# A change to a kernel

A Trainium2 kernel in Tile. Each change is traced through the code before it is run; then its result is given, and at the end why.

## The inputs

From the reference program:

~~~python
D_MODEL = 1024
BATCH = 1
SEQ = 256
DEPTH = 1
CHUNK = 64
MIX_WIDTH = D_MODEL
RET_WIDTH = MIX_WIDTH // 2
RWKV_WIDTH = MIX_WIDTH - RET_WIDTH
RET_HEADS = 4
RET_HEAD_DIM = RET_WIDTH // RET_HEADS
RWKV_HEAD_DIM = 64
RWKV_HEADS = RWKV_WIDTH // RWKV_HEAD_DIM
DECAY_LORA = 64
AAA_LORA = 64
GATE_LORA = 128
RWKV_COLS = 3 * RWKV_WIDTH + DECAY_LORA + AAA_LORA + GATE_LORA
IN_COLS = 4 * RET_WIDTH + RWKV_COLS
N_GROUPS = 4
EXPERTS_PER_GROUP = 8
N_EXPERTS = N_GROUPS * EXPERTS_PER_GROUP
TOP_K = 2
D_EXPERT = 512
MOE_BLOCK = 128
ROPE_BASE = 10000.0
NORM_EPS = 1e-6
RET_GN_EPS = 1e-5
RWKV_GN_EPS = 64e-5
HEAD_DIM = 64
MOBA_HEADS = 8
MOBA_WIDTH = MOBA_HEADS * HEAD_DIM
MOBA_BLOCK = 256
MOBA_TOPK = 3
MOBA_Q_CHUNK = 16
DIFF_HEADS = 4
DIFF_QK_DIM = HEAD_DIM
DIFF_V_DIM = 2 * HEAD_DIM
DIFF_WIDTH = DIFF_HEADS * DIFF_V_DIM
MIX_WIDTH_2 = MOBA_WIDTH + DIFF_WIDTH
IN_COLS_2 = sum(IN_SPLITS)
ATTN_Q_BLOCK = 128
ROPE_THETA = 10000.0
EPS = 1e-6
NEG_INF = -1e30
def setup_inputs(seed=0):
    out = dict(first_inputs(seed))
    for name, value in second_inputs(seed + 1).items():
        if name != "x":
            out[name + "_2"] = value
    return out
def setup_inputs(seed=0):
    import zlib
    import numpy as np
    out = dict(_drawn_inputs(seed))
    spreads = {}
    factors = {'ret_gn_gain': 2.711,
     'rwkv_k_k': 4.481,
     'b_route_group': 3.996,
     'attn_norm_2': 4.662,
     'q_norm_moba_2': 8.0,
     'k_norm_moba_2': 8.0,
     'q_norm_diff_2': 8.0,
     'k_norm_diff_2': 8.0,
     'lambda_q1_2': 3.144,
     'lambda_k2_2': 8.0,
     'moba_out_gain_2': 181.793,
     'diff_out_gain_2': 200.0,
     'ffn_norm_2': 174.021}
    for name, (base, spread) in spreads.items():
        noise = np.random.default_rng([zlib.crc32(name.encode()), seed]).standard_normal(out[name].shape)
        drawn = base * np.exp(spread * noise) if base else spread * noise
        out[name] = __import__('jax').numpy.asarray(drawn.astype(out[name].dtype))
    for name, factor in factors.items():
        out[name] = (out[name] * factor).astype(out[name].dtype)
    return out
~~~

## The kernel

This version passes the check below. Parts that the changes do not touch are left out, as marked.

~~~python
from collections import deque
from contextlib import ExitStack
from itertools import chain, repeat
import numpy as np
import concourse.bass as bass
import concourse.tile as tile
from concourse import mybir
F32 = mybir.dt.float32
F32R = mybir.dt.float32r
F16 = mybir.dt.float16
I32 = mybir.dt.int32
U32 = mybir.dt.uint32
AF = mybir.ActivationFunctionType
OP = mybir.AluOpType
AX = mybir.AxisListType
PSUM = bass.MemoryType.PSUM
DRAM = bass.MemoryType.DRAM
S, D = 256, 1024
RET_EPS, RWKV_EPS, EPS = 1e-5, 64e-5, 1e-6
E_HALF = 0.6065306597126334
LAM0 = 0.8 - 0.6
C_ORDER = (4, 0, 1, 3, 2, 5)
# ... lines 23 to 45 left out
    cols, at = [], {}
# ... lines 47 to 49 left out
        at[k] = (n, v.shape[1])
# ... lines 51 to 73 left out
CST_KEPT = 256
FM_ORDER = [(12, 13), (4, 0), (8, 5), (9, 1), (2, 10), (11, 6), (7, 3)]
WARM = (8, 0, 4, 0, 0, 5, 14, 2)
MR = 16
PLACES = (0, 1, 2, 3, 4, 5, 9, 6, 7, 8, 10, 11, 12)
ROUTE_LAG = 7
RAW, LOP = 4, 3
OUT_ORDER = (4, 6, 7, 5, 3, 0, 1, 2)
A_ORDER = (0, 1, 2, 3, 7, 4, 5, 6, 8, 9, 10)
GATE = 2.0 ** 15
D_PACE = 1.25
VEC = {}
def layout(x):
# ... lines 87 to 89 left out
    def tm(w, n=512):
        K, N = w.shape
        return w.reshape(K // 512, 4, 128, N // n, n).transpose(3, 0, 2, 1, 4).reshape(-1, 128, 4 * n)
    def fm(w, tiles):
        K, N = w.shape
        w = w.reshape(8, 128, N // 128, 128).transpose(2, 1, 0, 3)
        return np.stack([np.stack([w[i] for i in t], 1).reshape(128, 2048) for t in tiles])
# ... lines 97 to 102 left out
    def vec(name, v):
        nonlocal n
        v = v.reshape(-1, 128).T
        VEC[name] = (n, v.shape[1])
        cols.append(v)
        n += v.shape[1]
# ... lines 109 to 137 left out
class K:
    def __init__(self, ctx, tc, ins, out, dbg=None):
        self.ctx, self.tc, self.nc, self.i, self.out, self.dbg = ctx, tc, tc.nc, ins, out, dbg or {}
        self.n = 0
        self.pe = 0.0
        self.ps = ctx.enter_context(tc.tile_pool(name="ps", bufs=8, space=PSUM))
        self.cp = ctx.enter_context(tc.tile_pool(name="cp", bufs=1))
        self.hip = ctx.enter_context(tc.tile_pool(name="hip", bufs=4))
        self.raw = ctx.enter_context(tc.tile_pool(name="raw", bufs=RAW))
        self.lop = ctx.enter_context(tc.tile_pool(name="lop", bufs=LOP))
        self.hx = ExitStack()
        self.early = ExitStack()
    def t(self, pool, shape, dt=F32, tag=None, **k):
        self.n += 1
        return pool.tile(list(shape), dt, name=f"{tag or 't'}{self.n}", tag=tag or f"t{self.n}", **k)
    def bank(self, shape=(128, 512), dt=F32):
        return self.t(self.ps, shape, dt, tag="b")
    def dump(self, name, ap):
        if name in self.dbg:
            self.nc.sync.dma_start(self.dbg[name], ap)
    def unit(self, pool, dt=F32):
        return self.t(pool, [128, 1024], dt, tag="u")
    def ahead(self, srcs, depth=RAW):
# ... lines 161 to 163 left out
        def load():
            s = next(srcs, None)
            if s is not None:
                if callable(s):
                    loaded.append(s)
                    return
                loaded.append(self.unit(self.raw))
                nc.sync.dma_start(loaded[-1], s)
        def high():
            if loaded:
                r = loaded.popleft()
                r = r() if callable(r) else r
                hi = self.unit(self.hip, F32R)
                nc.scalar.activation(hi, r, AF.Copy)
                first.append((hi, r))
        def low():
            if first:
                hi, r = first.popleft()
                lo = self.unit(self.lop, F32R)
                nc.vector.tensor_tensor(lo, r, hi.bitcast(F32), OP.subtract)
                parts.append((hi, lo))
                load()
        for _ in range(depth):
# ... lines 187 to 201 left out
    def halves(chunks):
        for c in chunks:
            for j in range(2):
                yield c[:, j * 1024:j * 1024 + 1024]
    def mm(self, out, l, r, start=True, stop=True, **k):
        n = 1
        for x in r.shape[1:]:
            n *= x
        m = 1
        for x in l.shape[1:]:
            m *= x
        self.pe += (max(n, 64) / 2.4e3 * (1 if l.dtype != F32 else 4) + 0.01) * (1 if m > 64 else 0.5)
        self.nc.tensor.matmul(out, l, r, start=start, stop=stop, **k)
    def warm(self, n, x=None):
        if n:
            b = self.bank([128, 128])
            x = self.ident if x is None else x
            for _ in range(n):
                self.nc.tensor.matmul(b, x, x, start=True, stop=True)
    def tr(self, out, x):
        self.pe += 0.06
        self.nc.tensor.transpose(out, x, self.ident)
    def interleave(self, gens):
        wait = [0.0] * len(gens)
        live = dict(enumerate(gens))
        cond = {}
        while live:
            for n in list(cond):
                if cond[n]():
                    del cond[n]
                    wait[n] = self.pe
            ready = [n for n in live if n not in cond and wait[n] <= self.pe]
            if not ready:
                n = min((n for n in live if n not in cond), key=lambda n: wait[n])
                self.pe = max(self.pe, wait[n])
                ready = [n]
# ... lines 238 to 247 left out
    def mm3(self, out, lh, rh, start, stop):
        mm = self.mm
        mm(out, lh[0], rh[0], start=start, stop=False)
        mm(out, lh[0], rh[1], start=False, stop=False)
        mm(out, lh[1], rh[0], start=False, stop=stop)
    def c(self, name, a=None, b=None):
        o, n = CAT[name]
        return self.cst[:, o:o + n] if o < CST_KEPT else self.cst2[:, o - CST_KEPT:o - CST_KEPT + n]
    def v(self, name, j=0):
        o, n = VEC[name]
        return self.vec[:, o + j:o + j + 1]
    def setup(self):
        nc, i = self.nc, self.i
        self.cst = self.t(self.cp, [128, CST_KEPT], F32, "cst")
        self.h = self.t(self.hx.enter_context(self.tc.tile_pool(name="hx", bufs=1)), [128, 2, D], F32, "h")
        p = self.early.enter_context(self.tc.tile_pool(name="cp2", bufs=1))
# ... lines 264 to 281 left out
    def rstd(self, pool, ss, n, width, eps, bufs=2, tag="rs_r"):
        nc = self.nc
        m = self.t(pool, [128, width], F32, "rs_m", bufs=2)
        nc.gpsimd.tensor_scalar(m, ss, 1.0 / n if isinstance(n, (int, float)) else n, eps, op0=OP.mult, op1=OP.add)
        r = self.t(pool, [128, width], F32, tag, bufs=bufs)
        nc.gpsimd.tensor_tensor(r, m, self.mhalf[:, :width], OP.pow)
        return r
    def row_rstd(self, pool, x, scr, tag="rs_r"):
        ss = self.t(pool, [128, 1], F32, "ss", bufs=2)
        self.nc.scalar.activation(scr, x, AF.Square, accum_out=ss)
        return self.rstd(pool, ss, D, 1, EPS, tag=tag)
    def scaled(self, b, outs):
        for n, (hi, lo, g) in enumerate(outs):
            self.nc.scalar.activation(hi, b[:, n], AF.Copy, scale=g)
        for n, (hi, lo, g) in enumerate(outs):
            self.nc.vector.scalar_tensor_tensor(lo, b[:, n], g, hi.bitcast(F32), op0=OP.mult, op1=OP.subtract)
    def transposed(self, xs, gain, hi, lo, ws, warm=0):
        next(ws)
        for k2 in range(4):
            p = self.bank([128, 2, S])
            for j in range(2):
                for t in range(2):
                    k = 2 * k2 + j
                    self.tr(p[:, j, t * 128:t * 128 + 128], xs[t][:, k * 128:k * 128 + 128])
            self.scaled(p, [(hi[:, 2 * k2 + j], lo[:, 2 * k2 + j], self.v(gain, 2 * k2 + j)) for j in range(2)])
            if k2 != 2:
                next(ws)
        self.warm(warm)
    def phase_a(self):
        nc, tc, i = self.nc, self.tc, self.i
        with ExitStack() as cx:
            early, even, self.bx = ExitStack(), ExitStack(), ExitStack()
            self.ap = {n: {"first": early, "even": even}.get(n, cx).enter_context(
                           tc.tile_pool(name=f"a_{n}", bufs=1, side="right" if n == "even" else "left"))
                       for n in ("even", "odd", "mid", "end", "xt", "tiny", "late", "first")}
            T = lambda pool, shape, tag, dt=F32, **k: self.t(self.ap[pool], shape, dt, tag, **k)
# ... lines 318 to 324 left out
            def out_weights():
                yield lambda: ("fm", 3) in self.done
                early.close()
                pw = cx.enter_context(tc.tile_pool(name="pw", bufs=1))
                for k in OUT_ORDER:
                    placed.append(self.t(pw, [128, D], F32, f"wo{k}_"))
                    nc.sync.dma_start(placed[-1], i["wO"][0, k])
            def first_experts():
                yield lambda: ("out", 2) in self.done
                even.close()
                self.places.extend(self.new_place(2 if not n else 1, "right") for n in range(2))
                self.once = ExitStack()
                self.prefetch(self.once.enter_context(tc.tile_pool(name="once", bufs=2, side="right", reuse_waits="tile")))
                for _ in range(2):
                    self.prefetch()
# ... lines 340 to 359 left out
        places = [self.new_place() for _ in PLACES]
        self.places.extendleft(places[n] for n in reversed(PLACES))
# ... lines 362 to 437 left out
    def feature_tile(self, xt, zs, j, parts):
        nc = self.nc
        T = lambda shape, tag, dt=F32, **k: self.t(self.ap["first"], shape, dt, tag, **k)
# ... lines 441 to 463 left out
    def rwkv_setup(self):
        nc = self.nc
        zs = {}
        E = lambda shape, tag, dt=F32, **k: self.t(self.ap["first"], shape, dt, tag, **k)
        for tag, shape, n in (("sg", [128, 4, 65], 2), ("tl", [128, 2, S], 1), ("bbd", [128, 4, 128], 1), ("kbd", [128, 4, 128], 1),
                              ("NB", [128, 4, 2, 128], 2), ("nka", [128, 4, 128], 1), ("nkr", [128, 4, 128], 2),
                              ("Z", [128, 4, 128], 2), ("Sb", [128, 3, 128], 2)):
# ... lines 471 to 476 left out
        o, _ = VEC["rwkv_w0"]
# ... lines 478 to 487 left out
    def rwkv(self, p, zs, lora, gup):
        nc = self.nc
        E = lambda shape, tag, dt=F32, **k: self.t(self.ap["first"], shape, dt, tag, **k)
        T = lambda shape, tag, dt=F32, **k: self.t(self.ap[("even", "odd")[p % 2]], shape, dt, tag, **k)
        L = lambda shape, tag, dt=F32, **k: self.t(self.ap["end"], shape, dt, tag, **k)
        mm = self.mm
# ... lines 494 to 499 left out
        NBUF = 2
# ... lines 501 to 528 left out
        nc.scalar.activation(gam, gt, AF.Exp, scale=-E_HALF)
# ... lines 530 to 532 left out
        nc.scalar.activation(e2, cs, AF.Exp, scale=-E_HALF)
        nc.scalar.activation(e3, cs, AF.Exp, scale=E_HALF)
# ... lines 535 to 538 left out
        nc.scalar.activation(sq, kp, AF.Square, scale=self.v("rwkv_k_k", p))
        kr = E([128, S], "kr")
        nc.vector.tensor_scalar(kr, kp, self.v("rwkv_k_k", p), None, op0=OP.mult)
        k2 = E([128, S], "k2")
        nc.vector.tensor_scalar(k2, av, 1.0, self.v("rwkv_k_a", p), op0=OP.subtract, op1=OP.mult)
        nc.vector.scalar_tensor_tensor(k2, k2, 1.0, kp, op0=OP.add, op1=OP.mult)
# ... lines 545 to 605 left out
        X = T([128, 4, 64], "X")
        XT = T([128, 4, 128], "XT")
# ... lines 608 to 635 left out
        UU = rhs
# ... lines 637 to 649 left out
        G = T([128, 3, 64], "G")
        Q = T([128, 4, 64], "X")
# ... lines 652 to 693 left out
    def mid(self, cs):
        m = self.t(self.ap["first"], [128, 4], F32, "mid", bufs=2)
        self.nc.vector.tensor_copy(m, cs[:, :, 32])
        return m[:, :, None].to_broadcast([128, 4, 65])
    def col_sums(self, out, terms):
        for n, (l, r, left) in enumerate(terms):
            for h in range(2):
                hs = slice(64 * h, 64 * h + 64)
                self.mm(out[hs], l[:, hs] if left else l, r if left else r[:, hs],
                                      start=n == 0, stop=n == len(terms) - 1, skip_group_check=True)
# ... lines 704 to 727 left out
        mm = self.mm
# ... lines 729 to 742 left out
    def ret_heads(self, rt, n):
        nc = self.nc
        T = lambda shape, tag, dt=F32, **k: self.t(self.ap["tiny"], shape, dt, tag, **k)
# ... lines 746 to 781 left out
    def new_place(self, parts=1, side="left"):
        self.n += 1
        return [self.bx.enter_context(self.tc.tile_pool(name=f"mr{self.n}_{j}", bufs=1, side=side, reuse_waits="tile")) for j in range(parts)]
    def place(self, dt=F32, parts=False):
        self.places.rotate(-1)
        while not parts and len(self.places[-1]) > 1:
            self.places.rotate(-1)
        ps = [self.t(p, [128, 2048 // len(self.places[-1])], dt, tag="u" if p is self.lop else "mr") for p in self.places[-1]]
        return ps if parts else ps[0]
    def prefetch(self, pool=None):
        if self.src:
            if pool:
                r = [self.unit(pool) for _ in range(2)]
            else:
                if self.lop in self.places[0] and len(self.src) < 20:
                    self.places.popleft()
                r = self.place(parts=True)
                if len(r) < 2 and len(self.src) < 7:
                    r = [r[0][:, 0:1024], r[0][:, 1024:2048]]
            s = self.src.pop(0)
            n = 2048 // len(r)
            for j, z in enumerate(r):
                self.nc.sync.dma_start(z, s[:, j * n:j * n + n])
            r = [z.rearrange("p (k f) -> p k f", f=512) for z in r]
            self.wq.append(lambda k: r[k * len(r) // 4][:, k % (4 // len(r))])
    def phase_b(self):
        nc, tc, i = self.nc, self.tc, self.i
        mm = self.mm
        cx = ExitStack()
        pb = cx.enter_context(tc.tile_pool(name="pb", bufs=1))
        T = lambda shape, tag, dt=F32, **k: self.t(pb, shape, dt, tag, **k)
        xsh, xsl = (self.mix[:, n].rearrange("p k t -> p (k t)").rearrange("p (t d) -> p t d", t=2) for n in range(2))
        ones = T([128, 128], "ones")
        nc.gpsimd.memset(ones, 1.0)
        g8 = T([128, 2, 8], "g8")
        nc.gpsimd.memset(g8, -3e38)
# ... lines 818 to 821 left out
        go = T([128, 2, 4], "go")
        em = T([128, 2, 8], "em")
        ei = T([128, 2, 8], "ei", U32)
        o1 = T([128, 2, 32], "o1")
        o2 = T([128, 2, 32], "o2")
        M = T([128, 2, 32], "M")
        slot = T([128, 2, 32], "slot")
        lps = [self.bank([128, 36]) for _ in range(2)]
        rs = []
        def turn(t):
            bs = [self.bank([128, 4, 128]) for _ in range(2)]
            for k in range(8):
                self.tr(bs[k // 4][:, k % 4], self.h[:, t, k * 128:k * 128 + 128])
            rs.append(self.row_rstd(pb, self.h[:, t], self.unit(self.raw)))
            xt = self.unit(self.lop).rearrange("p (k s) -> p k s", k=8)
            for n, b in enumerate(bs):
                if t:
                    nc.vector.tensor_copy(xt[:, 4 * n:4 * n + 4], b)
                else:
                    nc.scalar.activation(xt[:, 4 * n:4 * n + 4], b, AF.Copy)
            return xt
        def logits(t, xt):
            for k in range(8):
                mm(lps[t], xt[:, k], self.wr[:, k], start=k == 0, stop=k == 7)
        def split(t):
            xs = self.unit(self.lop)
            nc.scalar.activation(xs, self.h[:, t], AF.Copy, scale=rs[t])
            nc.scalar.activation(xsh[:, t], xs, AF.Copy)
            nc.gpsimd.tensor_tensor(xsl[:, t], xs, xsh[:, t].bitcast(F32), OP.subtract)
        def choose(t):
            group = lambda z: z.rearrange("p (g e) -> p g e", g=4)
# ... lines 853 to 864 left out
            yield
            nc.vector.max(em[:, t], sel)
            yield
            nc.vector.max_index(ei[:, t], em[:, t], sel)
            yield
            for o, n in ((o1, 0), (o2, 1)):
                nc.vector.tensor_tensor(o[:, t], iota[:, 0:32], ei[:, t, n:n + 1].to_broadcast([128, 32]), OP.is_equal)
            yield
            nc.vector.tensor_tensor(M[:, t], o1[:, t], o2[:, t], OP.add)
        def count(t):
            b = self.bank([128, 32])
            mm(b, self.c("utri"), M[:, t], start=True, stop=not t)
            if t:
                mm(b, ones, M[:, 0], start=False, stop=True)
            nc.vector.scalar_tensor_tensor(slot[:, t], b, 1.0, M[:, t], op0=OP.add, op1=OP.mult)
        def hot(dp, q, t):
            nc.vector.tensor_tensor(dp[:, t], iota[:, None, 1:65].to_broadcast([128, 4, 64]),
                                    slot[:, t, 4 * q:4 * q + 4, None].to_broadcast([128, 4, 64]), OP.is_equal)
        def gather(b, k2, dp, t, x, first, last):
            for j in range(2):
                k = 2 * k2 + j
                mm(b[:, j], x[:, t, k * 128:k * 128 + 128], dp[:, t].rearrange("p e s -> p (e s)"),
                   start=first and j == 0, stop=last and j == 1, skip_group_check=True)
        xts = [turn(t) for t in range(2)]
        for t in range(2):
            logits(t, xts[t])
        del xts
        for t in range(2):
            split(t)
        self.places.appendleft([self.lop, self.lop])
        self.prefetch()
        self.warm(WARM[2])
        cs = [choose(t) for t in range(2)]
        for _ in range(ROUTE_LAG):
            next(cs[0])
        while next(cs[0], 1) is None:
            next(cs[1])
        for _ in range(2):
            next(cs[1])
        count(0)
        next(cs[1], None)
        dp = T([128, 2, 4, 64], "dp", F32R)
        hot(dp, 0, 0)
        for _ in cs[1]:
            pass
        bs = [self.bank([128, 2, S]) for _ in range(4)]
        for k2 in range(4):
            gather(bs[k2], k2, dp, 0, xsh, True, False)
        count(1)
        hot(dp, 0, 1)
        for k2 in range(4):
            gather(bs[k2], k2, dp, 0, xsl, False, False)
        ge = T([128, 2, 4], "ge")
        nc.vector.tensor_tensor(ge, g8[:, :, 0:4], gm[:, :, 0:1].to_broadcast([128, 2, 4]), OP.subtract)
        nc.scalar.activation(ge, ge, AF.Exp)
        self.warm(WARM[3])
        self.fg = self.unit(self.lop)
        nc.gpsimd.dma_start(self.fg[0:1], i["fgain"])
        self.dump("slot", slot)
        pend = None
        for q in range(8):
            if q:
                dp = self.t(self.own if q % 2 else pb, [128, 2, 4, 64], F32R, "dp")
                for t in range(2):
                    hot(dp, q, t)
            if q == 1:
                bs = [self.bank(), self.bank()]
                for dh in range(2):
                    mm(bs[dh], ones[0:1], self.fg[0:1, dh * 512:dh * 512 + 512])
                for dh in range(2):
                    nc.scalar.activation(self.fg[:, dh * 512:dh * 512 + 512], bs[dh], AF.Copy)
            xg = [self.unit(self.raw).rearrange("p (k s) -> p k s", k=4) for _ in range(2)]
            for k2 in range(4):
                if q:
                    bs = {k2: self.bank([128, 2, S])}
                for n, (t, x) in enumerate([(t, x) for t in range(2) for x in (xsh, xsl)]):
                    if q or t:
                        gather(bs[k2], k2, dp, t, x, n == 0, n == 3)
                for j in range(2):
                    k = 2 * k2 + j
                    if q or k2 % 2 == 0:
                        nc.scalar.activation(xg[k // 4][:, k % 4], bs[k2][:, j], AF.Copy, scale=self.v("norm2_gain", k))
                    else:
                        nc.vector.tensor_scalar(xg[k // 4][:, k % 4], bs[k2][:, j], self.v("norm2_gain", k), None, op0=OP.mult)
            if q == 0:
                ct = self.bank([128, 32])
                for t in range(2):
                    mm(ct, ones, M[:, t], start=t == 0, stop=t == 1)
                W, cmi = self.b_weights(pb, em, ge, o1, o2, ct)
            for pr in range(2):
                up = self.b_up(pb, 2 * q + pr, pr, xg)
                next(up)
                if not pend:
                    self.once.close()
                    self.own = cx.enter_context(tc.tile_pool(name="own", bufs=1, side="right", reuse_waits="tile"))
                else:
                    self.b_combine(*pend)
                cw = self.b_slots(pb, 2 * q + pr, pr, dp, W)
                next(up, None)
                pend = self.b_down(pb, 2 * q + pr, cw)
        self.b_combine(*pend)
        self.ahead_c()
        self.b_rest(pb, cmi, slot, W, xsh, xsl)
        self.dump("hmoe", self.h)
        cx.close()
        self.bx.close()
    def b_weights(self, pb, em, ge, o1, o2, ct):
        nc = self.nc
        T = lambda shape, tag, dt=F32, **k: self.t(pb, shape, dt, tag, **k)
        bc = lambda x: x[:, :, None].to_broadcast([128, 2, 32])
        gs = T([128, 2], "gs2")
        W = T([128, 2, 32], "W")
        w2 = T([128, 2, 2], "w2")
        ee = T([128, 2], "ee")
        nc.vector.tensor_reduce(gs, ge, AX.X, OP.add)
        nc.vector.tensor_tensor(ee, em[:, :, 1], em[:, :, 0], OP.subtract)
        nc.scalar.activation(ee, ee, AF.Exp)
        nc.vector.scalar_tensor_tensor(w2[:, :, 0], ee, 1.0, gs, op0=OP.add, op1=OP.mult)
        nc.vector.reciprocal(w2[:, :, 0], w2[:, :, 0])
        nc.vector.tensor_tensor(w2[:, :, 1], w2[:, :, 0], ee, OP.mult)
        nc.vector.tensor_tensor(o1, o1, bc(w2[:, :, 0]), OP.mult)
        nc.vector.tensor_tensor(o2, o2, bc(w2[:, :, 1]), OP.mult)
        nc.vector.tensor_tensor(W, o1, o2, OP.add)
        cm = T([128, 1], "cm")
        nc.vector.tensor_reduce(cm, ct, AX.X, OP.max)
        cmi = T([128, 1], "cmi", I32)
        nc.vector.tensor_copy(cmi, cm)
        self.dump("W", W)
        return W, cmi
    def b_up(self, pb, pair, pr, xg):
        nc = self.nc
        T = lambda shape, tag, dt=F32, **k: self.t(pb, shape, dt, tag, **k)
        bs = []
        for w in range(2):
            b = self.bank()
            bs.append(b)
            for kh in range(2):
                ws = [self.wq.pop(0) for _ in range(2)]
                for j in range(4):
                    k = 4 * kh + j
                    for e in range(2):
                        self.mm(b[64 * e:64 * e + 64], xg[kh][:, j, pr * 128 + 64 * e:pr * 128 + 64 * e + 64], ws[e](j),
                                start=k == 0, stop=k == 7, skip_group_check=True)
                self.prefetch()
                self.prefetch()
            if not w:
                yield
        self.hh = self.t(self.own, [128, 512], F32, "hh")
        nc.scalar.activation(self.hh, bs[0], AF.Silu)
        nc.vector.tensor_tensor(self.hh, self.hh, bs[1], OP.mult)
    def b_slots(self, pb, pair, pr, dp, W):
        nc = self.nc
        T = lambda shape, tag, dt=F32, **k: self.t(pb, shape, dt, tag, **k)
        b = self.bank()
        ds = [dp[:, t, 2 * pr:2 * pr + 2].rearrange("p e s -> p (e s)").bitcast(F32) for t in range(2)]
        for t in range(2):
            self.tr(b[:, t * 128:t * 128 + 128], ds[t])
        for t in range(2):
            self.mm(b[:, 256:258], ds[t], W[:, t, 2 * pair:2 * pair + 2], start=t == 0, stop=t == 1)
        cb = self.t(self.own, [128, S], F32R, "cb", bufs=2)
        sw = T([128, 1], "sw", bufs=2)
        nc.scalar.activation(cb, b[:, 0:256], AF.Copy)
        for e in range(2):
            nc.vector.tensor_copy(sw[64 * e:64 * e + 64], b[64 * e:64 * e + 64, 256 + e:257 + e])
        return cb, sw
    def b_down(self, pb, pair, cw):
        nc = self.nc
        T = lambda shape, tag, dt=F32, **k: self.t(pb, shape, dt, tag, **k)
        cb, sw = cw
        b = self.bank([128, 4, 128])
        for f in range(4):
            self.tr(b[:, f], self.hh[:, f * 128:f * 128 + 128])
        hT = self.t(self.own, [128, 4, 128], F32, "hT")
        nc.scalar.activation(hT, b, AF.Copy)
        yh, yl = self.unit(self.hip, F32R), self.unit(self.hip, F32R)
        for dh in range(2):
            b = self.bank()
            ws = [self.wq.pop(0) for _ in range(2)]
            for f in range(4):
                for e in range(2):
                    self.mm(b[64 * e:64 * e + 64], hT[:, f, 64 * e:64 * e + 64], ws[e](f), start=f == 0, stop=f == 3,
                            skip_group_check=True)
            self.prefetch()
            self.prefetch()
            o = slice(dh * 512, dh * 512 + 512)
            nc.scalar.activation(yh[:, o], b, AF.Copy, scale=sw)
            nc.vector.scalar_tensor_tensor(yl[:, o], b, sw, yh[:, o].bitcast(F32), op0=OP.mult, op1=OP.subtract)
        return cb, yh, yl
    def b_combine(self, cb, yh, yl):
        nc = self.nc
        for dh in range(2):
            for t in range(2):
                o = slice(dh * 512, dh * 512 + 512)
                b = self.bank()
                self.mm(b, cb[:, t * 128:t * 128 + 128], yh[:, o], start=True, stop=False)
                self.mm(b, cb[:, t * 128:t * 128 + 128], yl[:, o], start=False, stop=True)
                nc.vector.tensor_tensor(self.h[:, t, o], self.h[:, t, o], b, OP.add)
    def b_rest(self, pb, cmi, slot, W, xsh, xsl):
        nc, tc = self.nc, self.tc
        big = nc.values_load(cmi[0:1, 0:1], min_val=0, max_val=S)
        wv = self.i["wB"].rearrange("(p c e) r f -> p e c r f", c=6, e=2)
        with tc.If(big > 64):
            with tc.For_i(0, 16, 1) as iv:
                for e in range(2):
                    def chunks():
                        for c in range(6):
                            r = self.place()
                            nc.sync.dma_start(r, wv[bass.ds(iv, 1), e, c].rearrange("o r f -> (o r) f"))
                            yield r.rearrange("p (k f) -> p k f", k=4)
                    self.b_extra(pb, chunks(), slot[:, :, e], W[:, :, 0:2], e, xsh, xsl)
                tmp = self.place()[:, 0:128].rearrange("p (n t e) -> p n t e", n=2, t=2)
                for j, z in enumerate((slot, W)):
                    nc.vector.tensor_copy(tmp[:, j], z)
                    nc.vector.tensor_copy(z[:, :, 0:30], tmp[:, j, :, 2:32])
    def b_extra(self, pb, ws, slot, W, e, xsh, xsl):
        nc = self.nc
        T = lambda shape, tag, dt=F32, **k: self.t(pb, shape, dt, tag, **k)
        dps, xgs = [], []
        xg2 = self.place().rearrange("p (r k s) -> p r k s", r=2, k=8)
        for r in range(2):
            sl = T([128, 2], "sl")
            nc.vector.tensor_scalar(sl, slot, -(65.0 + 128 * r), None, op0=OP.add)
            dp = self.t(self.own if r else pb, [128, 2, 128], F32R, "dp")
            nc.vector.tensor_tensor(dp, self.c("iota")[:, None, :].to_broadcast([128, 2, 128]),
                                    sl[:, :, None].to_broadcast([128, 2, 128]), OP.is_equal)
            xg = xg2[:, r]
            for k in range(8):
                b = self.bank([128, 128])
                n = 0
                for x in (xsh, xsl):
                    for t in range(2):
                        self.mm(b, x[:, t, k * 128:k * 128 + 128], dp[:, t], start=n == 0, stop=n == 3)
                        n += 1
                nc.scalar.activation(xg[:, k], b, AF.Copy, scale=self.v("norm2_gain", k))
            dps.append(dp)
            xgs.append(xg)
        bs = [[self.bank(), self.bank()] for _ in range(2)]
        for w in range(2):
            for kh in range(2):
                c = next(ws)
                for r in range(2):
                    for j in range(4):
                        k = 4 * kh + j
                        self.mm(bs[r][w], xgs[r][:, k], c[:, j], start=k == 0, stop=k == 7)
        hTs, cws = [], []
        hT2 = self.place()[:, 0:1024].rearrange("p (r f s) -> p r f s", r=2, f=4)
        for r in range(2):
            hh = self.t(self.own, [128, 512], F32, "hh")
            nc.scalar.activation(hh, bs[r][0], AF.Silu)
            nc.vector.tensor_tensor(hh, hh, bs[r][1], OP.mult)
            b = self.bank([128, 4, 128])
            for f in range(4):
                self.tr(b[:, f], hh[:, f * 128:f * 128 + 128])
            hT = hT2[:, r]
            nc.scalar.activation(hT, b, AF.Copy)
            hTs.append(hT)
            b = self.bank()
            ds = [dps[r][:, t].bitcast(F32) for t in range(2)]
            for t in range(2):
                self.tr(b[:, t * 128:t * 128 + 128], ds[t])
            for t in range(2):
                self.mm(b[:, 256:258], ds[t], W[:, t], start=t == 0, stop=t == 1)
            cb = self.t(self.own, [128, S], F32R, "cb", bufs=2)
            sw = T([128, 1], "sw", bufs=2)
            nc.scalar.activation(cb, b[:, 0:256], AF.Copy)
            nc.vector.tensor_copy(sw, b[:, 256 + e:257 + e])
            cws.append((cb, sw))
        ys = [self.place(F32R) for _ in range(2)]
        ys = [(y[:, 0:D], y[:, D:]) for y in ys]
        for dh in range(2):
            c = next(ws)
            o = slice(dh * 512, dh * 512 + 512)
            for r in range(2):
# ... lines 1138 to 1140 left out
                yh, yl = ys[r]
                nc.scalar.activation(yh[:, o], b, AF.Copy, scale=cws[r][1])
                nc.vector.scalar_tensor_tensor(yl[:, o], b, cws[r][1], yh[:, o].bitcast(F32), op0=OP.mult, op1=OP.subtract)
        for r in range(2):
            self.b_combine(cws[r][0], *ys[r])
    def phase_c(self):
        nc, tc, i = self.nc, self.tc, self.i
        with ExitStack() as cx:
            pc = cx.enter_context(tc.tile_pool(name="pc", bufs=1, reuse_waits="tile"))
            T = lambda shape, tag, dt=F32, **k: self.t(pc, shape, dt, tag, **k)
# ... lines 1151 to 1174 left out
            self.dump("x2", self.h)
    def ahead_c(self):
        i = self.i
        ws = self.ahead(chain(self.halves(i["wC"][j] for j in range(12)), (i["wO"][1, k] for k in range(8))))
        self.ws = chain([next(ws) for _ in range(2)], ws)
    def c_norms(self, c):
        nc, pc = self.nc, c["pc"]
        T = lambda shape, tag, dt=F32, **k: self.t(pc, shape, dt, tag, **k)
# ... lines 1183 to 1185 left out
        for t in range(2):
# ... lines 1187 to 1200 left out
            yield 0.75
        for t, (hf, r1) in enumerate(hfs):
            yield 17.5
            nc.vector.tensor_scalar(self.h[:, t], hf, r1, None, op0=OP.mult)
        self.dump("x1", self.h)
    def c_tables(self, c, tmp):
        nc, pc = self.nc, c["pc"]
        T = lambda shape, tag, dt=F32, **k: self.t(pc, shape, dt, tag, **k)
# ... lines 1209 to 1229 left out
    def c_proj(self, c, xt, ws):
        for g in C_ORDER:
            yield 0.0
            ps = yield from self.tm_product(xt[0], xt[1], ws)
            if g in (2, 5):
                for t, p in enumerate(ps):
                    self.nc.scalar.activation(c["vs"][g // 3][:, t], p, AF.Copy, scale=c["r2"][t][0])
                self.done.add(("v", g // 3))
            else:
                for t, p in enumerate(ps):
                    self.got[g, t] = p
        self.done.add("features")
    def c_qk(self, c, g, t):
        nc, pc = self.nc, c["pc"]
        T = lambda shape, tag, dt=F32, **k: self.t(pc, shape, dt, tag, **k)
        yield lambda: (g, t) in self.got and {("r2", t), ("tables", t)} <= self.done
        p, (r2, q2) = self.got.pop((g, t)), c["r2"][t]
        kind, isk = divmod(g, 3)
        sq = T([128, 8, 64], "sq", bufs=3)
        nc.scalar.activation(sq.rearrange("p h d -> p (h d)"), p, AF.Square)
# ... lines 1250 to 1285 left out
    def c_scores(self, c, kind, h):
        nc, pc = self.nc, c["pc"]
        T = lambda shape, tag, dt=F32, **k: self.t(pc, shape, dt, tag, **k)
# ... lines 1289 to 1296 left out
        os = (slice(0, 128), slice(128, 384))
        for t, o in enumerate(os):
            nc.vector.tensor_reduce(mx[:, t:t + 1], s[:, o], AX.X, OP.max)
        nc.vector.tensor_scalar(mx, mx, -0.125, None, op0=OP.mult)
# ... lines 1301 to 1304 left out
    def c_turn(self, c, s):
        b = self.bank([128, 3, 128])
        for n in range(3):
            self.tr(b[:, n], s[:, n * 128:n * 128 + 128])
        pt = self.t(c["pc"], [128, 3, 128], F32, "pt", bufs=12)
        self.nc.scalar.activation(pt, b, AF.Copy)
        return pt
    def c_values(self, pt, b0, b1, v):
        self.mm(b0, pt[:, 0], v[:, 0])
        self.mm(b1, pt[:, 1], v[:, 0], start=True, stop=False)
        self.mm(b1, pt[:, 2], v[:, 1], start=False, stop=True)
# ... lines 1316 to 1357 left out
    def c_norm(self, c, g):
        nc, pc = self.nc, c["pc"]
        T = lambda shape, tag, dt=F32, **k: self.t(pc, shape, dt, tag, **k)
        yield lambda: ("o", 4 * g + 3) in self.done
        bs, sms = self.got.pop(("o", g)), self.got.pop(("sm", g))
# ... lines 1363 to 1401 left out
    def phase_d(self):
        nc, tc, i = self.nc, self.tc, self.i
        mm = self.mm
        NJ = 128
        ws = self.ahead(chain((i["wQ"][n] for n in range(16)), (i["down"][j] for j in range(NJ)), (i["up"][j] for j in range(NJ))))
        next(ws)
        cx = ExitStack()
        ga = cx.enter_context(tc.tile_pool(name="ga", bufs=1, side="right"))
# ... lines 1410 to 1415 left out
        hd = self.t(cx.enter_context(tc.tile_pool(name="hd", bufs=1, space=DRAM)), [128, 2, D], F32, "hd")
        nc.gpsimd.dma_start(hd, self.h)
        self.hx.close()
        d1 = cx.enter_context(tc.tile_pool(name="d1", bufs=1))
# ... lines 1420 to 1423 left out
        with tc.tile_pool(name="tk", bufs=1) as tk:
            T = lambda shape, tag, dt=F32, **k: self.t(tk, shape, dt, tag, **k)
# ... lines 1426 to 1433 left out
            def spend(cost):
                nonlocal owed
                owed += cost
                while side and owed > 0:
                    c = next(side[0], None)
                    if c is None:
                        side.popleft()
                    else:
                        owed -= c
                owed = min(owed, 0.5)
# ... lines 1444 to 1465 left out
        gb = cx.enter_context(tc.tile_pool(name="gb", bufs=1))
        self.g.append(self.t(gb, [128, 64, S], F32, "g1"))
        self.dump("idx", idx[:, 0:3])
        hot, gates, owed = deque(), None, 0.0
# ... lines 1470 to 1520 left out
    def d_first(self, d1, xn, parts, late):
        wh, wl = (z.rearrange("p (k f) -> p k f", k=8) for z in parts)
        b = self.bank([128, S])
        for k in range(8):
            self.mm3(b, (wh[:, k], wl[:, k]), (xn[0][:, k], xn[1][:, k]), k == 0, k == 7)
        if late:
            self.d_gelu(d1, *late)
        self.made += 1
        return b, self.made - 1
    def d_gelu(self, d1, b, j):
        nc = self.nc
        dst = self.g[j // 64][:, j % 64]
        n = 4 * self.units
        if n < S:
            nc.scalar.activation(dst[:, n:], b[:, n:], AF.Gelu)
        if n:
            g = self.t(d1, [128, S], F32, "gelu", bufs=2)
            nc.scalar.activation(g[:, 0:n], b[:, 0:n], AF.Gelu)
            nc.gpsimd.tensor_tensor(dst[:, 0:n], dst[:, 0:n], g[:, 0:n], OP.mult)
        self.blocks = j + 1
# ... lines 1541 to 1570 left out
    def d_top(self, tk, tv, ti, idx, t):
        nc = self.nc
        T = lambda shape, tag, dt=F32, **k: self.t(tk, shape, dt, tag, **k)
# ... lines 1574 to 1584 left out
        bs = T([128, 8, 16], "bs", bufs=2)
# ... lines 1586 to 1638 left out
    def d_hot(self, d1, idx, u):
        o = self.t(d1, [128, 2, 4, 128], F16, "oh", bufs=6)
        hi = self.t(d1, [128, 2, 4, 128], F16, "oh", bufs=6)[:, 0]
        self.nc.vector.tensor_tensor(o, self.c("iota")[:, None, None, :].to_broadcast([128, 2, 4, 128]),
                                     idx[:, 0:2, 4 * u:4 * u + 4, None].to_broadcast([128, 2, 4, 128]), OP.is_equal)
        return o, hi
    def d_weigh(self, idx, u, o, hi):
        nc = self.nc
        for n in range(4):
            nc.scalar.activation(hi[:, n], o[:, 0, n], AF.Copy, scale=idx[:, 2, 4 * u + n:4 * u + n + 1])
        nc.vector.tensor_tensor(o[:, 0], o[:, 0], idx[:, 3, 4 * u:4 * u + 4, None].to_broadcast([128, 4, 128]), OP.mult)
# ... lines 1650 to 1666 left out
def kernel(**inputs):
    import concourse.bacc as bacc
    from concourse.bass_utils import run_bass_kernel_spmd
    arrays = {f"in_{k}": v for k, v in layout(inputs).items()}
    nc = bacc.Bacc("TRN2", target_bir_lowering=False, num_devices=1)
    ins = {k: nc.dram_tensor(k, v.shape, mybir.dt.from_np(v.dtype), kind="ExternalInput").ap() for k, v in arrays.items()}
    out = nc.dram_tensor("out", (S, D), F32, kind="ExternalOutput").ap()
    with tile.TileContext(nc) as tc:
        build(tc, {k[3:]: v for k, v in ins.items()}, out)
    r = run_bass_kernel_spmd(nc, [arrays], core_ids=[0])
    return r.results[0]["out"].reshape(1, S, D)
~~~

## The check

Each version is built for the chip and then run in the instruction-level simulator with its race detector on. The run must end, and the outputs must be finite and agree with the reference within bounds. A version can fail by a data race, a semaphore race, a deadlock, NaN or inf, wrong values, a read of memory that it has not written, or a refusal by the build. The simulator fills memory that was never written with NaN and refuses most reads of bytes that still belong to an earlier tile. Tile gives a tile its slot at its first write; tiles of one tag take their slots in the order in which the code first writes them, while other ready work may be reordered; a deadlock over slots is found when the kernel is built.

## Change 1, to the kernel above

~~~diff
--- before.py
+++ after.py
@@ -921,50 +921,62 @@
         self.fg = self.unit(self.lop)
         nc.gpsimd.dma_start(self.fg[0:1], i["fgain"])
         self.dump("slot", slot)
+        def gathered(q, dp, k2s, xg, bs=None):
+            for k2 in k2s:
+                b = bs[k2] if bs else self.bank([128, 2, S])
+                for n, (t, x) in enumerate([(t, x) for t in range(2) for x in (xsh, xsl)]):
+                    if not bs or t:
+                        gather(b, k2, dp, t, x, n == 0, n == 3)
+                for j in range(2):
+                    k = 2 * k2 + j
+                    if q or k2 % 2 == 0:
+                        nc.scalar.activation(xg[k // 4][:, k % 4], b[:, j], AF.Copy, scale=self.v("norm2_gain", k))
+                    else:
+                        nc.vector.tensor_scalar(xg[k // 4][:, k % 4], b[:, j], self.v("norm2_gain", k), None, op0=OP.mult)
+        rows = lambda: [self.unit(self.raw).rearrange("p (k s) -> p k s", k=4) for _ in range(2)]
+        xg = rows()
+        gathered(0, dp, range(4), xg, bs)
+        ct = self.bank([128, 32])
+        for t in range(2):
+            mm(ct, ones, M[:, t], start=t == 0, stop=t == 1)
+        W, cmi = self.b_weights(pb, em, ge, o1, o2, ct)
         pend = None
-        for q in range(8):
-            if q:
-                dp = self.t(self.own if q % 2 else pb, [128, 2, 4, 64], F32R, "dp")
+        for n in range(16):
+            q, pr = divmod(n, 2)
+            up = self.b_up(pb, n, pr, xg)
+            next(up)
+            if not n:
+                self.once.close()
+                self.own = cx.enter_context(tc.tile_pool(name="own", bufs=1, side="right", reuse_waits="tile"))
+            if not pr and q < 7:
+                dp2 = self.t(pb if q % 2 else self.own, [128, 2, 4, 64], F32R, "dp")
                 for t in range(2):
-                    hot(dp, q, t)
-            if q == 1:
+                    hot(dp2, q + 1, t)
+            next(up, None)
+            if pend:
+                self.b_combine(*pend)
+            hT = self.b_turn()
+            cw = self.b_slots(pb, n, pr, dp, W)
+            if n == 15:
+                self.b_rest(pb, cmi, slot, W, xsh, xsl)
+            if n == 2:
                 bs = [self.bank(), self.bank()]
                 for dh in range(2):
                     mm(bs[dh], ones[0:1], self.fg[0:1, dh * 512:dh * 512 + 512])
                 for dh in range(2):
                     nc.scalar.activation(self.fg[:, dh * 512:dh * 512 + 512], bs[dh], AF.Copy)
-            xg = [self.unit(self.raw).rearrange("p (k s) -> p k s", k=4) for _ in range(2)]
-            for k2 in range(4):
-                if q:
-                    bs = {k2: self.bank([128, 2, S])}
-                for n, (t, x) in enumerate([(t, x) for t in range(2) for x in (xsh, xsl)]):
-                    if q or t:
-                        gather(bs[k2], k2, dp, t, x, n == 0, n == 3)
-                for j in range(2):
-                    k = 2 * k2 + j
-                    if q or k2 % 2 == 0:
-                        nc.scalar.activation(xg[k // 4][:, k % 4], bs[k2][:, j], AF.Copy, scale=self.v("norm2_gain", k))
-                    else:
-                        nc.vector.tensor_scalar(xg[k // 4][:, k % 4], bs[k2][:, j], self.v("norm2_gain", k), None, op0=OP.mult)
-            if q == 0:
-                ct = self.bank([128, 32])
-                for t in range(2):
-                    mm(ct, ones, M[:, t], start=t == 0, stop=t == 1)
-                W, cmi = self.b_weights(pb, em, ge, o1, o2, ct)
-            for pr in range(2):
-                up = self.b_up(pb, 2 * q + pr, pr, xg)
-                next(up)
-                if not pend:
-                    self.once.close()
-                    self.own = cx.enter_context(tc.tile_pool(name="own", bufs=1, side="right", reuse_waits="tile"))
-                else:
-                    self.b_combine(*pend)
-                cw = self.b_slots(pb, 2 * q + pr, pr, dp, W)
-                next(up, None)
-                pend = self.b_down(pb, 2 * q + pr, cw)
+            if not pr and q < 7:
+                xg2 = rows() if n else None
+                if n:
+                    gathered(q + 1, dp2, (0, 1), xg2)
+            pend = self.b_down(pb, hT, cw)
+            if pr and q < 7:
+                if n == 1:
+                    xg2 = rows()
+                gathered(q + 1, dp2, (2, 3) if n > 1 else range(4), xg2)
+                dp, xg = dp2, xg2
+        self.ahead_c()
         self.b_combine(*pend)
-        self.ahead_c()
-        self.b_rest(pb, cmi, slot, W, xsh, xsl)
         self.dump("hmoe", self.h)
         cx.close()
         self.bx.close()
@@ -1022,20 +1034,21 @@
         for t in range(2):
             self.mm(b[:, 256:258], ds[t], W[:, t, 2 * pair:2 * pair + 2], start=t == 0, stop=t == 1)
         cb = self.t(self.own, [128, S], F32R, "cb", bufs=2)
-        sw = T([128, 1], "sw", bufs=2)
+        sw = T([128, 1], "sw", bufs=3)
         nc.scalar.activation(cb, b[:, 0:256], AF.Copy)
         for e in range(2):
             nc.vector.tensor_copy(sw[64 * e:64 * e + 64], b[64 * e:64 * e + 64, 256 + e:257 + e])
         return cb, sw
-    def b_down(self, pb, pair, cw):
-        nc = self.nc
-        T = lambda shape, tag, dt=F32, **k: self.t(pb, shape, dt, tag, **k)
-        cb, sw = cw
+    def b_turn(self):
         b = self.bank([128, 4, 128])
         for f in range(4):
             self.tr(b[:, f], self.hh[:, f * 128:f * 128 + 128])
         hT = self.t(self.own, [128, 4, 128], F32, "hT")
-        nc.scalar.activation(hT, b, AF.Copy)
+        self.nc.scalar.activation(hT, b, AF.Copy)
+        return hT
+    def b_down(self, pb, hT, cw):
+        nc = self.nc
+        cb, sw = cw
         yh, yl = self.unit(self.hip, F32R), self.unit(self.hip, F32R)
         for dh in range(2):
             b = self.bank()
@@ -1062,6 +1075,7 @@
     def b_rest(self, pb, cmi, slot, W, xsh, xsl):
         nc, tc = self.nc, self.tc
         big = nc.values_load(cmi[0:1, 0:1], min_val=0, max_val=S)
+        kept, self.places = self.places, deque(p for p in list(self.places)[:-len(self.wq)] if len(p) == 1)
         wv = self.i["wB"].rearrange("(p c e) r f -> p e c r f", c=6, e=2)
         with tc.If(big > 64):
             with tc.For_i(0, 16, 1) as iv:
@@ -1076,6 +1090,7 @@
                 for j, z in enumerate((slot, W)):
                     nc.vector.tensor_copy(tmp[:, j], z)
                     nc.vector.tensor_copy(z[:, :, 0:30], tmp[:, j, :, 2:32])
+        self.places = kept
     def b_extra(self, pb, ws, slot, W, e, xsh, xsl):
         nc = self.nc
         T = lambda shape, tag, dt=F32, **k: self.t(pb, shape, dt, tag, **k)
@@ -1107,6 +1122,7 @@
                         k = 4 * kh + j
                         self.mm(bs[r][w], xgs[r][:, k], c[:, j], start=k == 0, stop=k == 7)
         hTs, cws = [], []
+        cb2 = self.place(F32R)[:, 0:512].rearrange("p (r s) -> p r s", r=2)
         hT2 = self.place()[:, 0:1024].rearrange("p (r f s) -> p r f s", r=2, f=4)
         for r in range(2):
             hh = self.t(self.own, [128, 512], F32, "hh")
@@ -1124,8 +1140,8 @@
                 self.tr(b[:, t * 128:t * 128 + 128], ds[t])
             for t in range(2):
                 self.mm(b[:, 256:258], ds[t], W[:, t], start=t == 0, stop=t == 1)
-            cb = self.t(self.own, [128, S], F32R, "cb", bufs=2)
-            sw = T([128, 1], "sw", bufs=2)
+            cb = cb2[:, r]
+            sw = T([128, 1], "sw", bufs=3)
             nc.scalar.activation(cb, b[:, 0:256], AF.Copy)
             nc.vector.tensor_copy(sw, b[:, 256 + e:257 + e])
             cws.append((cb, sw))
~~~

### Trace

1. The diff, hunk by hunk.
 - phase_b loop: the gather becomes `gathered(...)`, and the loop runs over n = 0..15 with q, pr = divmod(n, 2). It touches raw tag "u" (4 slots), "dp" in pb and own, and PSUM tag "b" (8 banks).
 - Same loop: the next quarter's hot matrix and gather are issued one quarter early. `b_combine` moves behind the second half of `b_up`.
 - Same loop: `b_rest` moves to n = 15, before the last `b_down`; `ahead_c` moves before the last combine.
 - b_slots: "sw" in pb goes from 2 to 3 buffers.
 - b_down is split into `b_turn` (hh to hT) and the rest.
 - b_rest: `self.places` is narrowed for its duration and restored.
 - b_extra: cb moves from own's "cb" to a `place(F32R)` tile; sw gets bufs=3.

2. Names and scopes. `gathered` has its own n, t, x, k, j, so the loop's n survives the call. `bs` at n = 2 is rebound in phase_b, but `gathered` sees only its parameter, which defaults to None. `dp2` and `xg2` are bound at even n and used at the following odd n. At n = 0 `xg2` is None; `if n == 1: xg2 = rows()` fills it before use. At n = 14 and 15 q = 7, so nothing refers to a ninth quarter.

3. Quarter 0's gather. The bank list `bs` was started by `gather(bs[k2], k2, dp, 0, xsh, True, False)` and continued with xsl. `if not bs or t` skips t = 0 and adds t = 1 for xsh and xsl, with last at n == 3. For later quarters all four terms run into a fresh bank, the first with start on j = 0 only. By the Trainium skill's PSUM page a `first_mm` clears the whole bank's bits in the written quadrants, so j = 1's first matmul overwrites and later ones add. Sums are complete in both cases.

4. Do the raw slots suffice? xg for q = 0 takes two. At n = 1 `rows()` takes the other two for q = 1. At n = 2 `rows()` needs two more: xg of q = 0 was last read by `b_up` of n = 1, already traced. At n = 3 the second half, k2 = 2 and 3, writes xg2[1]. A middle trip, n = 8, needs q = 5's tiles while q = 4's are live; q = 3's ended at n = 7. Two quarters at most are live, which is four units.

5. dp. q = 0's is in pb. At n = 0 `pb if q % 2 else self.own` puts q = 1 in own, after own was opened in the same trip. At n = 2, q = 2 goes to pb; q = 0's last reader was `b_slots` of n = 1. At n = 4, q = 3 goes to own; q = 1's last reader was `b_slots` of n = 3. At n = 12, q = 7 goes to own. One buffer per pool is enough.

6. Does hh or hT get overwritten early? `self.hh` of n is written in `next(up, None)`, after `b_turn` of n-1. hT of n is written by `b_turn`, after `b_down` of n-1 has read its hT. cb has two buffers: the pending one is read by `b_combine` before `b_slots` allocates another. yh and yl are consumed by that combine before the next `b_down`. All reuse follows program order, and Tile adds the waits.

7. PSUM: can tag "b" cycle? `b_up` holds two banks until hh. Combine, turn and slots each take banks that later issued evacuations free without needing another bank. At n = 0 the earlier four gather banks and ct have readers before `b_up`. No wait cycle over eight slots appears.

8. At n = 15 the last expert's down weights are still in `wq` during `b_rest`. Could `self.place()` overwrite or block on them? Each pair pops 8 in `b_up` and 4 in `b_down`. The stream has 12 chunks for each of 16 pairs, so 4 remain and src is exhausted. Each prefetch rotates once and uses `self.places[-1]`, so the four latest chunks sit in the last four entries. `list(self.places)[:-len(self.wq)]` removes exactly these. A remaining two-part place, lop's included, goes by `len(p) == 1`.

9. Are enough places left? Thirteen plus two were made, less four, less at most one two-part place: ten or eleven single ones. `b_extra` takes xg2, c0..c3, cb2, hT2, ys0, ys1, c4, c5: eleven. With ten, c5 falls on xg2's slot, whose last readers are the up matmuls before it. cb2 and ys keep their own slots until the combines. The next expert starts on c0's slot, which is finished. The chunk generator is consumed before `self.places = kept`. No cycle.

10. sw across `b_rest`: cw of n = 15 is live until the last `b_down`, so one of three slots is pinned. `b_extra` needs two for r = 0 and 1; e = 1 reuses these after e = 0's down products. Would the pinned slot be demanded in turn? Slots come from a free pool, so a released one serves. With the old two it would block, but three closes it. cb no longer uses own's "cb", whose n = 15 tile is live; the place tile closes that. hT2 is a place, so hT of n = 15 is untouched. "hh" and "dp" of n = 15 were last read by `b_turn` and `b_slots`, both before `b_rest`.

11. Values around `b_rest`. It shifts slot and W in place: `tensor_copy(z[:, :, 0:30], ...)`. The last reads of W by `b_slots` and of slot by `hot` (n = 12) precede it. Its additions to h, and the last pair's combine afterwards, both accumulate; order changes only rounding. xsh and xsl have no later writer in phase_b's printed lines.

12. New operand legality: `cb2[:, r]` is [128, 256] F32R in SBUF, written by ScalarE from PSUM as before; 512 columns fit in 2048. `b_combine` slices 128 columns of it. The pb growth is one [128, 1] buffer, too small to sum, and the total cannot be formed.

13. `ahead_c` before the last combine: hip has four slots, yh and yl of n = 15 hold two. Lines of `ahead` are left out, so the number of highs is unknown. A third high would wait for the combine, which needs only cb, yh, yl, h and a bank, none of them from ahead. Ready work on other engines may pass a waiting tile, so likely no cycle follows. Raw is free after the last `b_up`.

14. The once/own switch stays after the first half of pair 0, as `self.once.close()` precedes the first own tile. fg is broadcast at n = 2 in place, row 0 read by the matmuls before the copies write it; the order is kept by dependency.

15. Weighing: no fault is found. The riskiest access is `b_rest` writing places while four weight chunks and cw are live; the slice by `len(self.wq)`, the three sw buffers and `cb2` close it. Residual risk lies in slot handling across the dynamic loop and the unprinted part of `ahead`. The forecast is a pass.

Verdict before the run: it passes the check (chance of passing: 83 in 100).

### Result

The version deadlocked.

~~~text
DeadlockException: Deadlock detected!
Tile sw1099_5609 (needed by I-5431, BassTileConditionalBlock from kernel.py::1080) is waiting for a slot of tag 'sw' of pool 'pb' (bufs=3); only 1 of that tag's slots is held (by sw1064_5413), but this control-flow block can't start until as many are free as its body uses.
If the tiles on a line above must be live at the same time, raise bufs= for their tag or give some of them another tag.
  line 1690, in kernel: with tile.TileContext(nc) as tc:
~~~

## Trying a fix

The message's `sw1064_5413` is the `sw` that `b_slots` makes at n = 15; `b_down` reads it only after `b_rest`. Counting names from there, `sw1099_5609` is the first `sw` in `b_extra`, for e = 0 and r = 0. The conditional body makes four tiles of this tag, two per expert, though no more than two need be live. One of three slots is held, so two are free; since the block still waits, its body evidently uses the third too. The holder's reader comes after the block, so the wait never ends. The new place of `b_rest` at n = 15 set this off. The body needs `sw` storage that no outer tile holds. Unused columns of the hT2 place supply it without another SBUF allocation, whereas raising `bufs` could let the body use the added slot as well.

~~~diff
--- before.py
+++ after.py
@@ -1124,5 +1124,6 @@
         hTs, cws = [], []
         cb2 = self.place(F32R)[:, 0:512].rearrange("p (r s) -> p r s", r=2)
-        hT2 = self.place()[:, 0:1024].rearrange("p (r f s) -> p r f s", r=2, f=4)
+        hp = self.place()
+        hT2 = hp[:, 0:1024].rearrange("p (r f s) -> p r f s", r=2, f=4)
         for r in range(2):
             hh = self.t(self.own, [128, 512], F32, "hh")
@@ -1142,5 +1143,5 @@
                 self.mm(b[:, 256:258], ds[t], W[:, t], start=t == 0, stop=t == 1)
             cb = cb2[:, r]
-            sw = T([128, 1], "sw", bufs=3)
+            sw = hp[:, 1024 + r:1025 + r]
             nc.scalar.activation(cb, b[:, 0:256], AF.Copy)
             nc.vector.tensor_copy(sw, b[:, 256 + e:257 + e])
~~~

The body then asks for no slot of tag `sw`, so the tile held for n = 15 cannot stop it. Columns 1024 and 1025 lie in the 2048-column F32 place beyond hT2, and each is fully written before its reads. The place lives until the down evacuations, before the next expert reuses it, and SBUF does not grow. Tags `hh`, `dp` and `b` have no holder across the block. The remaining risk is a second fault hidden in the places or in the unprinted part of `ahead`. Chance of passing: 77 in 100.

The patched version passed the check.

The pass confirms that taking the body's values off tag `sw` ends the wait; that the body used a third slot stays an inference. It cures the fault and keeps the new order, at the price of holding the `hT2` place until the down evacuations; the patched version was not run on a chip. `bufs=3` in `b_slots` looks spare now. The output shown does not say whether `big > 64` held in the run, so the pass shows that the block can be scheduled but not that the values of its body were tested; the down products in `b_extra`, which must read `hT2`, are also among the left-out lines. The slice `[:-len(self.wq)]` would yield no place with an empty `wq`, which does not occur here.

## Why change 1 failed

The message itself states the rule: a control-flow block starts only when as many slots of a tag are free as its body uses. The holder's last reader cannot go first either, because the PSUM bank it reads has tag "b", as do the block's banks, and tiles of one tag are first written in code order. In the original kernel `b_rest` followed the last `b_down` and `b_combine`, so no `sw` was live.

On a chip. The build stops while the instructions are being ordered, so no program exists and nothing reaches a chip.

The trace in hindsight. Step 10 failed. It asked the right question, "Would the pinned slot be demanded in turn?", then answered "Slots come from a free pool, so a released one serves" and "three closes it". That treats the body's tiles as ordinary code taking slots one at a time, but they sit inside `with tc.If(big > 64):`, which is scheduled as one discrete unit. It took the number live at once, two, for the number of slots that the body uses. The same step saw that `cb` had been moved to a place tile because n = 15's own "cb" is live; the same reason applied to `sw` in the next line. Step 15 repeated the error in naming "the three sw buffers" as a closing line.

To carry over. When a dynamic block is moved between a tile's write and its last read, check each tag that the block's body also allocates: the body's whole slot use has to be free while the outer tile is held, so one extra buffer may not suffice.
